# A change to a kernel

A Trainium2 kernel in Tile for eight cores. Each change is traced through the code before it is run; then its result is given, and at the end why.

## The inputs

From the reference program:

~~~python
D_MODEL = 1024
BATCH = 1
SEQ = 512
DEPTH = 2
HEAD_DIM = 64
HEADS_PER_GROUP = 4
GROUP_WIDTH = HEADS_PER_GROUP * HEAD_DIM
N_MIXERS = 4
D_MIX = N_MIXERS * GROUP_WIDTH
MLA_Q_RANK = 192
MLA_KV_RANK = 128
MLA_NOPE_DIM = HEAD_DIM
MLA_ROPE_DIM = 32
MLA_V_DIM = HEAD_DIM
ROPE_THETA = 10000.0
Q_BLOCK = 128
MOBA_BLOCK = 256
MOBA_TOPK = 3
MOBA_Q_CHUNK = 32
CONV_WIDTH = 31
NUM_BUCKETS = 32
MAX_DISTANCE = 1024
NORM_EPS = 1e-6
COLS_MLA = MLA_Q_RANK + MLA_KV_RANK + MLA_ROPE_DIM
COLS_SB = 3 * GROUP_WIDTH
COLS_MOBA = 3 * GROUP_WIDTH
COLS_CONV = 2 * GROUP_WIDTH
COLS_GATE = D_MIX
D_IN_PROJ = COLS_MLA + COLS_SB + COLS_MOBA + COLS_CONV + COLS_GATE
SPLITS = [COLS_MLA, COLS_MLA + COLS_SB, COLS_MLA + COLS_SB + COLS_MOBA,
          COLS_MLA + COLS_SB + COLS_MOBA + COLS_CONV]
kernel_name = "hymba_mla_stickbreak_moba_conformer"
_drawn_inputs = setup_float32
def setup_float32(seed: int = 0) -> dict:
    key = jax.random.key(0)
    ks = jax.random.split(key, 16)
    f32 = jnp.float32
    def nrm(k, shape, fan_in):
        return jax.random.normal(k, shape, f32) * (fan_in ** -0.5)
    def gain(k, shape):
        return 1.0 + 0.05 * jax.random.normal(k, shape, f32)
    return {
        "x": jax.random.normal(ks[0], (BATCH, SEQ, D_MODEL), f32),
        "pre_norm_g": gain(ks[1], (DEPTH, D_MODEL)),
        "w_in": nrm(ks[2], (DEPTH, D_MODEL, D_IN_PROJ), D_MODEL),
        "mla_q_norm_g": gain(ks[3], (DEPTH, MLA_Q_RANK)),
        "mla_w_uq": nrm(ks[4], (DEPTH, MLA_Q_RANK, HEADS_PER_GROUP * (MLA_NOPE_DIM + MLA_ROPE_DIM)), MLA_Q_RANK),
        "mla_kv_norm_g": gain(ks[5], (DEPTH, MLA_KV_RANK)),
        "mla_w_ukv": nrm(ks[6], (DEPTH, MLA_KV_RANK, HEADS_PER_GROUP * (MLA_NOPE_DIM + MLA_V_DIM)), MLA_KV_RANK),
        "rel_bias": 0.2 * jax.random.normal(ks[7], (NUM_BUCKETS, HEADS_PER_GROUP), f32),
        "conv_dw_w": nrm(ks[8], (DEPTH, CONV_WIDTH, GROUP_WIDTH), CONV_WIDTH),
        "conv_dw_b": 0.02 * jax.random.normal(ks[9], (DEPTH, GROUP_WIDTH), f32),
        "conv_ln_g": gain(ks[10], (DEPTH, GROUP_WIDTH)),
        "conv_ln_b": 0.02 * jax.random.normal(ks[11], (DEPTH, GROUP_WIDTH), f32),
        "conv_pw_w": nrm(ks[12], (DEPTH, GROUP_WIDTH, GROUP_WIDTH), GROUP_WIDTH),
        "conv_pw_b": 0.02 * jax.random.normal(ks[13], (DEPTH, GROUP_WIDTH), f32),
        "w_out": nrm(ks[14], (DEPTH, D_MIX, D_MODEL), D_MIX),
        "post_norm_g": gain(ks[15], (DEPTH, D_MODEL)),
    }
def setup_float32(seed=0):
    import zlib
    import numpy as np
    out = dict(_drawn_inputs(seed))
    spreads = {}
    factors = {'mla_q_norm_g': 6.989,
     'mla_kv_norm_g': 3.938,
     'conv_ln_b': 3.807,
     'conv_dw_b': 2.779,
     'conv_pw_b': 3.793}
    for name, (base, spread) in spreads.items():
        noise = np.random.default_rng([zlib.crc32(name.encode()), seed]).standard_normal(out[name].shape)
        drawn = base * np.exp(spread * noise) if base else spread * noise
        out[name] = __import__('jax').numpy.asarray(drawn.astype(out[name].dtype))
    for name, factor in factors.items():
        out[name] = (out[name] * factor).astype(out[name].dtype)
    return out
def setup_inputs():
    return {k: jnp.asarray(v).astype(jnp.bfloat16) for k, v in setup_float32(0).items()}
~~~

## The kernel

This version passes the check below. Parts that the changes do not touch are left out, as marked.

~~~python
import contextlib
import math
import types
import numpy as np
import concourse.bass as bass
from concourse import mybir
from concourse.replica_groups import get_cc_xor_peer_info, get_hbm_peer
BF = mybir.dt.bfloat16
F32 = mybir.dt.float32
F32R = mybir.dt.float32r
ACT = mybir.ActivationFunctionType
OP = mybir.AluOpType
AX = mybir.AxisListType
GROUPS = [list(range(8))]
EPS = 1e-6
NEG = -30000.0
ORDERS = ((
    "K1 K kT xk CV cem ce Q qT xg xx V vsm xv cast lq kmr UQ VM KN vml qm km r12 qmr SM nmb Pb zcm XS x4 "
    "zc TAP cvs Db G CT csrc tc MS nma Pa sp CUM gem ge MT aT PTbA PTbD bst crs sg cn PVO PVS ST oas2 "
    "oas1 to Da AT cv2 PTaA PTaD csem cse GC gecm PVM gec sT obs tm W PW sgc OP1 yc ym OP2 OP3 "
), (
    "K1 K kT xk CV cem ce Q qT xg xx V vsm xv lq kmr UQ VM KN vml qm km r12 qmr SM nmb Pb zcm XS x4 zc "
# ... lines 23 to 25 left out
BUCKET_STARTS = [1, 2, 3, 4, 5, 6, 7, 8, 9, 10, 11, 12, 13, 14, 15, 16,
                 21, 27, 35, 46, 59, 77, 99, 128, 166, 216, 280, 363, 470]
def input_shard_spec():
    return {"x": (None, ("core_a", "core_b", "hbm"), None)}
def bf16_array(a):
    import ml_dtypes
    return np.asarray(a, np.float32).astype(ml_dtypes.bfloat16)
# ... lines 33 to 81 left out
def kernel(tc, ins, outs):
# ... lines 83 to 88 left out
    bvec = nc.dram_tensor("bias_vec", [4096], BF)
# ... lines 90 to 94 left out
    with tc.sbuf_pool(name="sb", bufs=1) as sb, \
            tc.psum_pool(name="ps", bufs=1) as pp, contextlib.ExitStack() as stack:
        def st(name, shape, dt=BF):
            return sb.tile(shape, dt, name=name)
        def tmp(name, shape, dt=BF):
            return sb.tile(shape, dt, name=name, tag=name)
        def bank(b, dt=F32):
            return pp.tile([128, 512 if dt == F32 else 1024], dt, name=f"bank{b}", tag=f"b{b}")
        def order(inst, after, sync=True):
            cls = mybir.DependencyClass.Sync if sync else mybir.DependencyClass.NoSync
            tc.add_manual_dep(inst.ins, after.ins.name,
                              mybir.DependencyInfo(cls, mybir.DependencyReason.DATA), reason="order")
        def load(out, in_, after=None, eng=None):
            d = (eng or nc.sync).dma_start(out=out, in_=in_)
            if after is not None:
                order(d, after)
            return d
        class InOrder:
            def __init__(self, eng):
                self.eng, self.last = eng, None
            def follow(self, inst):
                if self.last is not None:
                    order(inst, self.last, sync=False)
                self.last = inst
                return inst
            def __getattr__(self, name):
                call = getattr(self.eng, name)
                return lambda *a, **k: self.follow(call(*a, **k))
# ... lines 123 to 131 left out
        cb = st("cb", [128, 1280])
        anti = cb[:, 0:128]
        neg_tri, neg_one = cb[:, 128:256], cb[:, 256:384]
        sb_mask = cb[:, 384:640].rearrange("p (k q) -> p k q", k=2)
        ml_mask = cb[:, 640:896]
        far_to_own, own_to_far = cb[:, 896:1024], cb[:, 1024:1152]
        picks = cb[:, 1152:1280].rearrange("p (o t c) -> p o t c", o=2, t=2)
        cf = st("cf", [128, 320], F32)
        junkw = st("junkw", [128, 512])
        x4 = st("x4", [128, 544])
        epst = st("epst", [128, 1], F32)
        pool.memset(junkw[:], 0.0)
        pair = st("pair", [128, 128], F32)
        vec.tensor_copy(pair[:], pair_b)
        def warm(n):
            w = bank(7)
            for _ in range(n):
                pe.matmul(w[:], junkw[:, 0:128], junkw[:], start=True, stop=True)
        warm(6)
        gpre = st("gpre", [128, 2, 512])
        gpost = st("gpost", [128, 2, 512])
        def load_gain(t, src, l, after=None):
            for half in range(2):
                a = src[l:l + 1, 512 * half:512 * half + 512]
                load(out=t[64 * half:64 * half + 64, l], in_=bass.AP(
                    tensor=a.tensor, offset=a.offset, ap=[[0, 64], [1, 512]]), after=after,
                     eng=nc.sync if after or not half else nc.scalar)
        load_gain(gpre, ins["pre_norm_g"], 0)
        nc.scalar.preload_act_table_set("natural_log_exp_and_others")
        def load_gains(after):
            for half in range(2):
                a = ins["post_norm_g"][:, 512 * half:512 * half + 512]
                load(out=gpost[64 * half:64 * half + 64], in_=bass.AP(
                    tensor=a.tensor, offset=a.offset, ap=[[0, 64], [1024, 2], [1, 512]]), after=after)
            load_gain(gpre, ins["pre_norm_g"], 1, after)
        dwraw = st("dwraw", [32, 2, 32])
        oh = sb.tile([33, 1024], BF, name="oh", tag="yn")
        relb = st("relb", [33, 4])
        vec.memset(relb[32:33, :], NEG)
        wms = [st(f"wm{l}", [128, 8, 384]) for l in range(2)]
        wqkvs = [st(f"wqkv{l}", [128, 8, 3, 2, 64]) for l in range(2)]
        wcs = [st(f"wc{l}", [128, 8, 2, 64]) for l in range(2)]
        wghs = [st(f"wgh{l}", [128, 8, 3, 64]) for l in range(2)]
        wgcs = [st(f"wgc{l}", [128, 8, 256]) for l in range(2)]
        wos = [st(f"wo{l}", [128, 8, 1024]) for l in range(2)]
        def wi(l):
            return w_in[l].rearrange("(c p) n -> p c n", p=128)
        def load_wm(l, after=None):
            wm = wms[l]
            load(out=wm[:, :, 0:352], in_=wi(l)[:, :, 0:352], after=after)
        def swap_wm(l):
            wm = wms[l]
            pool.tensor_copy(wm[:, :, 352:368], wm[:, :, 336:352])
            pool.tensor_copy(wm[:, :, 368:384], wm[:, :, 320:336])
        def load_qkv(l, i, after=None):
            for m in range(2):
                d = load(out=wqkvs[l][:, :, i, m, :],
                         in_=wi(l)[:, :, bass.ds(352 + 768 * m + 256 * i + sh * 64, 64)], after=after)
            return d
        def load_wc(l, after=None):
            for i in range(2):
                d = load(out=wcs[l][:, :, i, :], in_=wi(l)[:, :, bass.ds(1888 + 256 * i + sh * 64, 64)],
                         after=after)
            return d
        def load_wg(l, after=None):
            for m in range(3):
                load(out=wghs[l][:, :, m], in_=wi(l)[:, :, bass.ds(2400 + 256 * m + sh * 64, 64)], after=after)
        def load_wgc(l, after=None):
            load(out=wgcs[l][:], in_=wi(l)[:, :, 3168:3424], after=after)
        def load_wo(l, after, parts=range(4)):
            for n in parts:
                if n < 2:
                    load(out=wos[l][64 * n:64 * n + 64, 0:4, :],
                         in_=w_out[l][256 * n + 256:256 * n + 512].rearrange("(h d) n -> d h n", d=64),
                         after=after)
                else:
                    c, row = ((6, 768), (4, 0))[n - 2]
                    load(out=wos[l][:, c:c + 2, :],
                         in_=w_out[l][row:row + 256].rearrange("(c p) n -> p c n", p=128), after=after)
        load_wm(0)
        load_qkv(0, 1)
        glat = st("glat", [128, 2, 3])
        load(out=cf[:], in_=cf_dram[bass.ds(spid, 1)].rearrange("o p n -> (o p) n"))
        pool.memset(x4[:, 0:32], 0.0)
        pool.memset(epst[:], EPS)
        load(out=relb[0:32, :], in_=ins["rel_bias"][:, :], eng=nc.gpsimd)
        load(out=oh[:], in_=oh_dram[:, :], eng=nc.gpsimd)
        load(out=glat[:, :, 0], in_=ins["mla_q_norm_g"][:, 0:128].rearrange("o p -> p o"), eng=nc.gpsimd)
        load(out=glat[0:64, :, 1], in_=ins["mla_q_norm_g"][:, 128:192].rearrange("o p -> p o"), eng=nc.gpsimd)
        load(out=glat[:, :, 2], in_=ins["mla_kv_norm_g"][:, :].rearrange("o p -> p o"), eng=nc.gpsimd)
        load(out=dwraw[0:31], in_=ins["conv_dw_w"][:, :, bass.ds(ppid * 32, 32)].rearrange("l t c -> t l c"),
             eng=nc.gpsimd)
        load(out=dwraw[31:32], eng=nc.gpsimd,
             in_=ins["conv_dw_b"][:, bass.ds(ppid * 32, 32)].rearrange("(o l) c -> o l c", o=1))
        uqa = st("uqa", [128, 2, 96])
        uqb = st("uqb", [64, 2, 96])
        uq = ins["mla_w_uq"]
        ukv = st("ukv", [128, 2, 128])
        bv = sb.tile([4, 1024], BF, name="bv", tag="ge")
        hank = st("hank", [128, 2, 2, 128])
        lnp = st("lnp", [128, 2, 2, 2])
        lnpf = st("lnpf", [128, 2, 2, 2], F32)
        wpw = st("wpw", [128, 2, 2, 256])
        pwb = st("pwb", [128, 2, 2])
        def bias_table():
            for i in range(2):
                ps = bank(5 + i)
                pe.matmul(ps[0:4, :], relb[:], oh[:, 512 * i:512 * i + 512], start=True, stop=True)
                act.copy(bv[:, 512 * i:512 * i + 512], ps[0:4, :])
            act.dma_start(out=bvec[:].rearrange("(h n) -> h n", h=4), in_=bv[:])
        def load_hank(after):
            for half in range(2):
                for pb in range(4):
                    a = bvec[bass.ds(sh * 1024 + 64 * pb + (64 - 64 * shf if half else 32), 1)]
                    load(out=hank[32 * pb:32 * pb + 32, half].rearrange("p j (r a) -> p (j r) a", a=32),
                         in_=bass.AP(tensor=a.tensor, offset=a.offset, ap=[[1, 32], [64, 8], [1, 32]]),
                         after=after)
        def load_mla(after):
            load(out=uqa[:], in_=uq[:, 0:128, bass.ds(sh * 96, 96)].rearrange("l r n -> r l n"), after=after)
            load(out=uqb[:], in_=uq[:, 128:192, bass.ds(sh * 96, 96)].rearrange("l r n -> r l n"), after=after)
            load(out=ukv[:], in_=ins["mla_w_ukv"][:, :, bass.ds(sh * 128, 128)].rearrange("l r n -> r l n"),
                 after=after)
        def load_small(after):
            small = [(lnp[:, n], src.rearrange("l (c p) -> p l c", p=128))
                     for n, src in enumerate((ins["conv_ln_g"], ins["conv_ln_b"]))]
            small.append((pwb[:], ins["conv_pw_b"].rearrange("l (c p) -> p l c", p=128)))
            small.append((wpw[:].rearrange("p l c n -> p (l c) n"),
                          ins["conv_pw_w"].rearrange("l (c p) n -> p (l c) n", p=128)))
            for out, in_ in small:
                load(out=out, in_=in_, after=after)
        ident_r = st("ident_r", [128, 128], F32R)
        vec.tensor_copy(ident_r[:], ident)
        ones = st("ones", [128, 128])
        vec.memset(ones[:], 1.0)
        ones15 = st("ones15", [128, 128])
        vec.memset(ones15[:], 1.5)
        wuqa = st("wuqa", [128, 2, 128], F32R)
        wuqb = st("wuqb", [64, 2, 128], F32R)
        wukv = st("wukv", [128, 2, 128], F32R)
        def cast_mla():
            for dst, src in ((wuqa, uqa), (wuqb, uqb)):
                pool.tensor_copy(dst[:, :, 0:96], src[:])
                pool.tensor_copy(dst[:, :, 96:112], src[:, :, 80:96])
                pool.tensor_copy(dst[:, :, 112:128], src[:, :, 64:80])
            pool.tensor_copy(wukv[:], ukv[:])
        dwts = [st(f"dwt{l}", [128, 9], F32) for l in range(2)]
        wdw = [st(f"wdw{l}", [128, 8, 32]) for l in range(2)]
        def taps_table():
            ps = bank(3)
            for l in range(2):
                for r in range(4):
                    pe.matmul(ps[32 * r:32 * r + 32, 9 * l:9 * l + 9], dwraw[:, l, :],
                              ip[0:32, 256 + 9 * r:265 + 9 * r], start=True, stop=True,
                              tile_position=(0, 32 * r))
            for l in range(2):
                vec.tensor_copy(dwts[l][:], ps[:, 9 * l:9 * l + 9])
            for l in range(2):
                pool.tensor_tensor(wdw[l][:], ip[:, 292:324].unsqueeze(1).to_broadcast([128, 8, 32]),
                                   dwts[l][:, 0:8].unsqueeze(2).to_broadcast([128, 8, 32]), OP.mult)
        def rsqrt(out, in_):
            act.activation(out, in_, ACT.Ln, bias=epst[0:out.shape[0], :])
            act.activation(out, out, ACT.Exp, scale=-0.5)
        def rstd_pair(name, ss):
            ps = bank(3)
            pe.matmul(ps[:, 0:1], pair[:], ss, start=True, stop=True)
            r = tmp(name, [128, 1], F32)
            rsqrt(r[:], ps[:, 0:1])
            return r
        def sum_squares(name, src):
            junk = tmp("sqjunk", [128, 512])
            ss = tmp(name, [128, 1], F32)
            act.activation(junk[:], src, ACT.Square, accum_out=ss[:])
            return ss
        hgs_all = [[st(f"hg{l}{i}", [128, 4, 8, 32]) for i in range(2)] for l in range(2)]
        lgs = [st(f"lg{l}", [128, 3, 8, 64], F32R) for l in range(2)]
        cgs = [st(f"cg{l}", [64, 8, 32]) for l in range(2)]
        obgs = [st(f"obg{l}", [64, 8, 32]) for l in range(2)]
        oags = [st(f"oag{l}", [128, 8, 32]) for l in range(2)]
        ktps = [st(f"ktp{l}", [128, 256]) for l in range(2)]
        xgps = [st(f"xgp{l}", [128, 128]) for l in range(2)]
        vsps = [st(f"vsp{l}", [128, 2, 2, 64]) for l in range(2)]
        xalls = [st(f"xall{i}", [128, 8, 256]) for i in range(2)]
        every = hgs_all[0] + hgs_all[1] + lgs + cgs + obgs + oags + ktps + xgps + vsps + xalls
        evt = st("evt", [1, 24])
        cc = stack.enter_context(
            tc.collective(replica_groups=GROUPS, shared_outs=[t[:] for t in every], sems=20))
        slots = list(cc.sems)
        def broadcast(dst, src, pattern, how):
            recv = slots.pop(0)
            with tc.high_priority():
                inc = cc.remote_dma_broadcast_einops(dst, src, remote_sem=recv, **{how: pattern})
                pool.follow(cc.last_trigger)
                cc.wait_inc(recv, inc, acquire=[dst])
                e = pool.memset(evt[0:1, len(slots):len(slots) + 1], 0.0)
            return e
        def exchange(dst, src):
            recv = slots.pop(0)
            for arm in tc.SwitchCoreId([mybir.EngineType.Pool], n=128):
                peer = get_hbm_peer(arm.pa)
                cc.remote_dma(dst, src, remote_sem=recv, pid=peer.peer_pid,
                              routing_id=peer.peer_routing_id, dma_engine_mask=peer.peer_dma_mask)
            cc.wait_inc(recv, 16, acquire=[dst])
        stats = [st(f"stat{q}", [128, 4], F32) for q in range(2)]
        vec.memset(stats[1][:], 0.0)
        wrow = [4 * (k % 2) + k // 2 for k in range(8)]
        def mm(*a, **k):
            k["skip_group_check"] = True
            return pe.matmul(*a, **k)
        def sig_min(e, v):
            vec.tensor_scalar(e, v, -40.0, None, OP.max)
        def sig_act(e):
            act.activation(e, e, ACT.Exp, scale=-1.0)
            act.activation(e, e, ACT.Ln, bias=1.0)
            act.activation(e, e, ACT.Exp, scale=-1.0)
        def times(out, a, b):
            vec.tensor_tensor(out, a, b, OP.mult)
        xcur = xb[:]
        for l in range(2):
            wm, wqkv, wc, wgh, wgc, wo = wms[l], wqkvs[l], wcs[l], wghs[l], wgcs[l], wos[l]
            if l == 0:
                junk = tmp("yg", [128, 512], F32)
                act.activation(junk[:], xcur, ACT.Square, accum_out=stats[0][:, 3:4])
                rstd = rstd_pair("prs", stats[0][:, 3:4])
                bias_table()
                warm(1)
            h = tmp("h", [128, 512], F32R)
            tps = (bank(2), bank(4))
            hgs = hgs_all[l]
            hts = []
            htl = tmp("htl", [128, 8, 64])
            halves = [slice(256 * i, 256 * i + 256) for i in range(2)]
            for cols in halves:
                vec.scalar_tensor_tensor(h[:, cols], xcur[:, cols], rstd[:], gpre[:, l, cols],
                                               OP.mult, OP.mult)
            for i, cols in enumerate(halves):
                for j in (2 * i, 2 * i + 1):
                    mm(tps[i][:, 128 * (j % 2):128 * (j % 2) + 128], h[:, 128 * j:128 * j + 128], ident_r[:],
                       start=True, stop=True)
                ht8 = st(f"ht{l}{i}", [128, 4, 4, 64])
                ht = ht8[:, :, 0, :]
                (act.copy if i else vec.tensor_copy)(
                    ht, tps[i][:, 0:256].rearrange("p (c r) -> p c r", c=4))
                vec.tensor_copy(ht8[:, :, 1:4, :], ht.unsqueeze(2).to_broadcast([128, 4, 3, 64]))
                e_h = broadcast(hgs[i][:], ht8[:].rearrange("p c h (f a) -> p c (h f) a", f=2),
                                "R p c S a -> S p c R a", how="rearrange")
                hts.append(ht)
            for i in range(2):
                vec.tensor_tensor(
                    htl[:, 4 * i:4 * i + 4], tps[i][:, 0:256].rearrange("p (c r) -> p c r", c=4),
                    hts[i], OP.subtract)
            def own(k):
                return hts[k // 4][:, k % 4, :]
            def full(k):
                return hgs[k // 4], k % 4
            if l == 0:
                swap_wm(0)
                warm(2)
            sg, sgc = tmp("sg", [128, 384]), tmp("sgc", [128, 128])
            gec = tmp("gec", [128, 128], F32)
            def gate_mm(b):
                gcp = bank(b)
                for o in range(2):
                    for k in range(8):
                        mm(gcp[:, 64 * o:64 * o + 64], wgc[:, wrow[k], 128 * o:128 * o + 128], own(k),
                           start=k == 0, stop=k == 7)
                return gcp
            lat = bank(6)
            latv = lat[:, 0:192].rearrange("p (s r) -> p s r", s=3)
            pieces = ((0, 0, 0, 128), (2, 0, 192, 320), (1, 0, 128, 192), (1, 64, 320, 384))
            for n in range(2):
                for s, p0, c0, c1 in pieces:
                    p1 = p0 + c1 - c0
                    for k in range(8):
                        mm(latv[p0:p1, s, :], wm[:, wrow[k], c0:c1], htl[:, k, :] if n else own(k),
                           start=n == 0 and s == 0 and k == 0, stop=k == 7 and n == 1,
                           tile_position=(0, p0))
            lsq = tmp("lsq", [128, 3, 64])
            act.activation(lsq[:], latv, ACT.Square)
            warm(1)
            lst = bank(4)
            mm(lst[:, 0:64], ones[:], lsq[:, 0, :], start=True, stop=False)
            mm(lst[:, 0:64], ones[0:64, :], lsq[0:64, 1, :], start=False, stop=True)
            mm(lst[:, 64:128], ones15[:], lsq[:, 2, :], start=True, stop=True)
            if l == 0:
                taps_table()
                load_wc(0, after=e_h)
                load_qkv(0, 0, after=e_h)
                load_mla(e_h)
                load_qkv(0, 2, after=e_h)
            lrs = tmp("lrs", [128, 2, 64], F32)
            lts = st(f"lts{l}", [128, 3, 64], F32R)
            pool.memset(lts[96:128, 1, :].bitcast(F32), 0.0)
            k1 = tmp("k1", [96, 64], F32)
            k2 = tmp("k2", [96, 64], F32)
            vec.tensor_tensor(k1[64:96, :], latv[64:96, 1, :], cf[64:96, 0:64], OP.mult)
            vec.tensor_tensor(k2[64:96, :], latv[96:128, 1, :], cf[96:128, 0:64], OP.mult)
            vec.tensor_tensor(lts[64:96, 1, :], k1[64:96, :], k2[64:96, :], OP.add)
            act.activation(lrs[:].rearrange("p s r -> p (s r)"), lst[:, 0:128], ACT.Ln,
                                 bias=epst[:], scale=1.0 / 192)
            act.activation(lrs[:], lrs[:], ACT.Exp, scale=-0.5)
            for s, n, r in ((0, 128, 0), (1, 64, 0), (2, 128, 1)):
                vec.scalar_tensor_tensor(lts[0:n, s, :], latv[0:n, s, :], glat[0:n, l, s:s + 1],
                                               lrs[0:n, r, :], OP.mult, OP.mult)
            lg = lgs[l]
            e_l = broadcast(lg[:], lts[:], "R p s a -> S p s R a", how="repeat")
            if l == 0:
                load(out=cb[:], in_=cb_src[:, :], after=e_l)
                load_hank(e_l)
                load_wg(0, e_l)
                load_small(e_l)
                load_wgc(0, after=e_l)
                load_gains(e_l)
                load_wo(0, e_l, (0,))
            else:
                load_wg(1, e_l)
                load_qkv(1, 2, after=e_l)
                load_wgc(1, after=e_l)
                load_wo(1, e_l, (0,))
            lgq = tmp("lgq", [128, 2, 8, 32], F32R)
            class Softmax:
                def __init__(self, tag):
                    self.tag = tag
                def maxes(self):
                    self.nm = tmp(f"nm{self.tag}", [128, 2], F32)
                    for t, s in enumerate(self.s):
                        vec.tensor_reduce(self.nm[:, t:t + 1], s, AX.X, OP.max, negate=True)
                def exps(self):
                    self.rs = tmp(f"rs{self.tag}", [128, 2], F32)
                    self.P = tmp(f"P{self.tag}", [128, 768])
                    for t, (s, lo, n) in enumerate(zip(self.s, (0, 256), (256, 512))):
                        act.activation(self.P[:, lo:lo + n], s, ACT.Exp,
                                       bias=self.nm[:, t:t + 1], accum_out=self.rs[:, t:t + 1])
                def norm(self):
                    vec.reciprocal(self.rs[:], self.rs[:])
                    self.D = tmp(f"D{self.tag}", [128, 2, 128])
                    vec.tensor_tensor(self.D[:], ident.unsqueeze(1).to_broadcast([128, 2, 128]),
                                      self.rs[:].unsqueeze(2).to_broadcast([128, 2, 128]), OP.mult)
                def transposes(self, banks):
                    P, D = self.P, self.D
                    self.pa, self.pb = bank(banks[0]), bank(banks[1])
                    for kb in range(2):
                        mm(self.pa[:, 256 * kb:256 * kb + 128], P[:, 128 * kb:128 * kb + 128], D[:, 0, :],
                           start=True, stop=True)
                        mm(self.pa[:, 256 * kb + 128:256 * kb + 256], P[:, 256 + 128 * kb:384 + 128 * kb],
                           D[:, 1, :], start=True, stop=True)
                    for kb in range(2, 4):
                        mm(self.pb[:, 128 * (kb - 2):128 * (kb - 1)], P[:, 256 + 128 * kb:384 + 128 * kb],
                           D[:, 1, :], start=True, stop=True)
                    self.PT = tmp(f"PT{self.tag}", [128, 768])
                def copy_a(self):
                    act.copy(self.PT[:, 0:512], self.pa[:])
                def copy_b(self):
                    vec.tensor_copy(self.PT[:, 512:768], self.pb[:, 0:256])
            def pv(b, v, PT):
                o = bank(b)
                for kb in range(4):
                    for t in range(2):
                        if kb < 2:
                            src = PT[:, 256 * kb + 128 * t:256 * kb + 128 * t + 128]
                        elif t:
                            src = PT[:, 256 + 128 * kb:384 + 128 * kb]
                        else:
                            continue
                        mm(o[64 * t:64 * t + 64, 0:128], v(kb), src, start=kb == 0,
                           stop=kb == (3 if t else 1), tile_position=(0, 64 * t))
                return o
            def gated(dst, o, m):
                for t in range(2):
                    times(dst[:, 4 * t:4 * t + 4].rearrange("p s a -> p (s a)"), o[64 * t:64 * t + 64, 0:128],
                          sg[64 * t:64 * t + 64, 128 * m:128 * m + 128])
            v = types.SimpleNamespace()
            moba, mla = Softmax("b"), Softmax("a")
            kT, qT = st(f"kT{l}", [128, 256]), tmp("qT", [128, 256])
            ce, xg = tmp("ce", [128, 128], F32), st(f"xg{l}", [128, 128])
            ktp, xgp, vsp = ktps[l], xgps[l], vsps[l]
            zns = (512, 256)
            zcs = [tmp(f"zc{i}", [128, n], F32) for i, n in enumerate(zns)]
            sps = [tmp(f"sp{i}", [128, n]) for i, n in enumerate(zns)]
            km, qm = tmp("km", [96, 512], F32R), tmp("qm", [96, 256], F32R)
            r1, r2 = tmp("r1", [96, 256], F32), tmp("r2", [96, 256], F32)
            vml, vsm = tmp("vml", [128, 4, 64]), st(f"vsm{l}", [128, 2, 2, 64])
            cvs, aT = tmp("cvs", [128, 128]), tmp("aT", [128, 768])
            ge = tmp("gate", [128, 384], F32)
            bst, bag, crs = tmp("bst", [64, 6], F32), tmp("bag", [64, 2], F32), tmp("crs", [64, 1], F32)
            cn = tmp("cn", [64, 256])
# ... lines 517 to 525 left out
            def zreg(kb, t):
                if kb < 2:
                    return v.z[0][:, 256 * kb + 128 * t:256 * kb + 128 * t + 128]
                return v.z[1][:, 128 * (kb - 2):128 * (kb - 2) + 128]
            def spreg(kb, t):
                if kb < 2:
                    return sps[0][:, 256 * kb + 128 * t:256 * kb + 128 * t + 128]
                return sps[1][:, 128 * (kb - 2):128 * (kb - 2) + 128]
            class Step:
                def K1():
                    v.kps = bank(2)
                    keys(range(4))
                def K():
                    keys(range(4, 8))
                def kT():
                    act.copy(kT[:], v.kps[:, 0:256])
                def xk():
                    exchange(ktp[:], kT[:])
                def xx():
                    exchange(xgp[:], xg[:])
                def xv():
                    exchange(vsp[:], vsm[:])
                def lq():
                    pool.tensor_copy(lgq[:], lg[:, 0:2, :, bass.ds(phf * 32, 32)])
                def Q():
                    v.qps = getattr(v, "qps", None) or bank(3)
                    for k in range(8):
                        hg, kk = full(k)
                        mm(v.qps[:, 0:256], wqkv[:, wrow[k], 0].rearrange("p m d -> p (m d)"),
                           hg[:, kk], start=k == 0, stop=k == 7)
                def qT():
                    act.mul(qT[:], v.qps[:, 0:256], 0.125)
                def CV():
                    v.cp = bank(4)
                    for i in (1, 0):
                        for k in range(8):
                            hg, kk = full(k)
                            for t in range(2):
                                mm(v.cp[64 * t:64 * t + 64, 128 * i:128 * i + 128], wc[:, wrow[k], i, :],
                                   hg[:, kk, 4 * t:4 * t + 4, :], start=k == 0, stop=k == 7,
                                   tile_position=(0, 64 * t))
                def cem():
                    sig_min(ce[:], v.cp[:, 128:256])
                def ce():
                    sig_act(ce[:])
                def xg():
                    times(xg[:], v.cp[:, 0:128], ce[:])
                def SM():
                    v.z = (bank(0), bank(1))
                    moba.s = (bank(5)[:, 0:256], bank(6)[:])
                    def keyt(kb, p0):
                        return (ktp if kb % 2 else kT)[p0:p0 + 64, 128 * (kb // 2):128 * (kb // 2) + 128]
                    def sb(kb):
                        out, t0 = (v.z[0][:, 256 * kb:256 * kb + 256], 0) if kb < 2 else (zreg(kb, 1), 128)
                        mm(out, keyt(kb, 0), qT[0:64, t0:256], start=kb in (0, 2), stop=False,
                           tile_position=(0, 0))
                    def mo(kb):
                        for t in range(kb // 2, 2):
                            mm(moba.s[t][:, 128 * kb:128 * kb + 128], qT[64:128, 128 * t:128 * t + 128],
                               keyt(kb, 64), start=kb == 0, stop=False, tile_position=(64, 0))
# ... lines 586 to 590 left out
                    for t in (1, 0):
                        mm(moba.s[t], anti, hank[:, :, 1 - t:2, :].rearrange("p h j x -> p j h x"),
                           start=False, stop=True)
                def zcm():
                    for zc, z, n in zip(zcs, v.z, zns):
                        vec.tensor_scalar(zc[:], z[:, 0:n], 30.0, None, OP.min)
                def zc():
                    for zc in zcs:
                        act.activation(zc[:], zc[:], ACT.Exp)
                        act.activation(zc[:], zc[:], ACT.Ln, bias=1.0)
                def sp():
                    for sp, zc, z, n in zip(sps, zcs, v.z, zns):
                        vec.tensor_tensor(sp[:], z[:, 0:n], zc[:], OP.max)
                nmb, Pb, Db = moba.maxes, moba.exps, moba.norm
                def UQ():
                    v.ups = getattr(v, "ups", None) or bank(3)
                    mm(v.ups[:, 0:256], wuqa[:, l, :], lgq[:, 0], start=True, stop=False)
                    mm(v.ups[:, 0:256], wuqb[:, l, :], lgq[0:64, 1], start=False,
                       stop=True)
                def KN():
                    v.knp = bank(2)
                    mm(v.knp[:], wukv[:, l, :], lg[:, 2], start=True, stop=True)
                def VM():
                    v.ups = getattr(v, "ups", None) or bank(3)
                    for t in range(4):
                        mm(v.ups[:, 256 + 64 * t:320 + 64 * t],
                           lg[:, 2, 2 * t:2 * t + 2, :].rearrange("p r a -> p (r a)"),
                           wukv[:, l, 64:128], start=True, stop=True)
                def kmr():
                    pool.tensor_copy(km[64:96, :].rearrange("p (r a) -> p r a", r=8), lg[64:96, 1])
                def km():
                    act.copy(km[0:64, :], v.knp[0:64, :])
                def qm():
                    act.mul(qm[0:64, :], v.ups[0:64, 0:256], 96 ** -0.5)
                def r12():
                    vec.tensor_tensor(r1[64:96, :], v.ups[64:96, 0:256], cf[64:96, 64:320], OP.mult)
                    vec.tensor_tensor(r2[64:96, :], v.ups[96:128, 0:256], cf[96:128, 64:320], OP.mult)
                def qmr():
                    vec.tensor_tensor(qm[64:96, :], r1[64:96, :], r2[64:96, :], OP.add)
                def vml():
                    vec.tensor_copy(vml[:], v.ups[:, 256:512].rearrange("p (t d) -> p t d", t=4))
                def XS():
                    v.xs = bank(4)
                    mm(v.xs[:, 0:4], junkw[:, 0:128], junkw[:, 0:4], start=True, stop=False)
                    for data, far in ((xg, 0), (xgp, 1)):
                        for off in range(2):
# ... lines 637 to 649 left out
                def x4():
                    vec.tensor_copy(x4[:, 32:544], v.xs[:])
                def TAP():
                    v.cv = bank(4)
                    for g in range(8):
                        for j in range(4):
                            c0 = 32 + 128 * j - 4 * g
                            mm(v.cv[32 * j:32 * j + 32, 0:128], wdw[l][:, g, :], x4[:, c0:c0 + 128],
                               start=g == 0, stop=g == 7, tile_position=(0, 32 * j))
                def cvs():
                    act.activation(cvs[:], v.cv[:, 0:128], ACT.Identity, bias=dwts[l][:, 8:9])
                def CT():
                    v.ctp = bank(4, BF)
                    for i in range(2):
                        pe.transpose(v.ctp[0:64, 128 * i:128 * i + 128], cvs[:, 64 * i:64 * i + 64], ident)
                def csrc():
                    vec.tensor_copy(
                        csrc[:].rearrange("p (j i) c -> p i j c", i=2),
                        v.ctp[0:64, 0:256].rearrange("p (i j c) -> p i j c", i=2, j=4))
                def cast():
                    cast_mla()
                def tc():
                    e = broadcast(cg[:], csrc[:], "R p S a -> S p R a", how="rearrange")
                    if l == 0:
                        load_wo(0, e, (1, 2, 3))
                    else:
                        load_wo(1, e, (1, 2, 3))
                def V():
                    v.qps = getattr(v, "qps", None) or bank(3)
                    for t in range(2):
                        for k in range(8):
                            hg, kk = full(k)
                            mm(v.qps[:, 256 + 128 * t:384 + 128 * t],
                               hg[:, kk, 4 * t:4 * t + 4, :].rearrange("p r a -> p (r a)"),
                               wqkv[:, wrow[k], 2].rearrange("p m d -> p (m d)"), start=k == 0, stop=k == 7)
                def vsm():
                    vec.tensor_copy(vsm[:].rearrange("p t m d -> p (t m d)"), v.qps[:, 256:512])
                def MS():
                    mla.s = (bank(3)[:, 0:256], bank(2)[:])
                    for t, s in enumerate(mla.s):
                        mm(s, qm[:, 128 * t:128 * t + 128], km[:, 0:256 + 256 * t], start=True, stop=False)
                        mm(s[:, 256 * t:256 * t + 256], ident, ml_mask, start=False, stop=True)
                nma, Pa, Da = mla.maxes, mla.exps, mla.norm
                def CUM():
                    za, zb = v.z
                    mm(za[:, 0:256], neg_tri, sps[0][:, 0:256], start=False, stop=False)
                    mm(za[:, 0:256], far_to_own, sps[0][:, 256:512], start=False, stop=False)
                    mm(za[:, 256:512], neg_tri, sps[0][:, 256:512], start=False, stop=False)
                    mm(za[:, 256:512], own_to_far, sps[0][:, 0:256], start=False, stop=False)
                    for kb in range(2):
                        for k2 in (2, 3):
                            mm(zreg(kb, 1), neg_one, spreg(k2, 1), start=False, stop=k2 == 3)
                    mm(zb[:, 0:256], neg_tri, sps[1][:], start=False, stop=False)
                    mm(zb[:, 0:128], far_to_own, sps[1][:, 128:256], start=False, stop=True)
                    mm(zb[:, 128:256], own_to_far, sps[1][:, 0:128], start=False, stop=True)
                def aT():
                    act.activation(aT[:, 0:512], v.z[0][:], ACT.Exp)
                    act.activation(aT[:, 512:768], v.z[1][:, 0:256], ACT.Exp)
                def MT():
                    moba.transposes((6, 5))
                PTbA, PTbD = moba.copy_a, moba.copy_b
                def AT():
                    mla.transposes((2, 3))
                PTaA, PTaD = mla.copy_a, mla.copy_b
                def G():
                    v.gp = bank(7)
                    for m in (1, 2, 0):
                        for k in range(8):
                            for t in range(2):
                                mm(v.gp[64 * t:64 * t + 64, 128 * m:128 * m + 128], wgh[:, wrow[k], m],
                                   full(k)[0][:, full(k)[1], 4 * t:4 * t + 4, :], start=k == 0, stop=k == 7,
                                   tile_position=(0, 64 * t))
                def gem():
                    sig_min(ge[:], v.gp[:, 0:384])
                def ge():
                    sig_act(ge[:])
                def sg():
                    times(sg[:], v.gp[:, 0:384], ge[:])
                def PVS():
                    v.osb = pv(0, lambda kb: values(kb, 0), aT)
                def PVO():
                    v.omo = pv(6, lambda kb: values(kb, 1), moba.PT)
                def PVM():
                    v.oml = pv(1, lambda kb: vml[:, kb, :], mla.PT)
                def oas1():
                    gated(oas[0:64], v.osb, 1)
                def oas2():
                    gated(oas[64:128], v.omo, 2)
                def to():
                    broadcast(oag[:], oas[:], "R p S a -> S p R a", how="rearrange")
                def obs():
                    gated(obs[:], v.oml, 0)
                def tm():
                    e = broadcast(obg[:], obs[:], "R p S a -> S p R a", how="rearrange")
                    if l == 0:
                        load_wm(1, after=e)
                        load_qkv(1, 1, after=e)
                        load_qkv(1, 0, after=e)
                        load_wc(1, after=e)
                        swap_wm(1)
                def bst():
                    vec.bn_stats(bst[:], cgf)
                    vec.bn_aggr(bag[:], bst[:])
                def crs():
                    rsqrt(crs[:], bag[:, 1:2])
                def cn():
                    vec.tensor_scalar(cn[:], cgf, bag[:, 0:1], crs[:], OP.subtract, OP.mult)
                    if l == 0:
                        vec.tensor_copy(lnpf[:], lnp[:])
                def ST():
                    v.stp = bank(4, BF)
                    for c in range(2):
                        pe.transpose(v.stp[:, 64 * c:64 * c + 64], cn[:, 128 * c:128 * c + 128],
                                     ident[0:64, 0:64])
                def cv2():
                    for c in range(2):
                        vec.tensor_scalar(cv2[:, c, :], v.stp[:, 64 * c:64 * c + 64], lnpf[:, 0, l, c:c + 1],
                                          lnpf[:, 1, l, c:c + 1], OP.mult, OP.add)
                def csem():
                    sig_min(cse[:], cv2f)
                def cse():
                    sig_act(cse[:])
                def sT():
                    pool.tensor_tensor(sT[:].rearrange("p c r -> p (c r)"), cv2f, cse[:], OP.mult)
                def GC():
                    v.gcp = gate_mm(6)
                def gecm():
                    sig_min(gec[:], v.gcp[:, 0:128])
                def gec():
                    sig_act(gec[:])
                def sgc():
                    times(sgc[:], v.gcp[:, 0:128], gec[:])
                def PW():
                    v.pw = bank(4)
                    for o in range(2):
                        for c in range(2):
                            mm(v.pw[:, 64 * o:64 * o + 64], wpw[:, l, c, 128 * o:128 * o + 128], sT[:, c, :],
                               start=c == 0, stop=c == 1)
                def yc():
                    for o in range(2):
                        vec.scalar_tensor_tensor(yc[:, o, :], v.pw[:, 64 * o:64 * o + 64], pwb[:, l, o:o + 1],
                                                 sgc[:, 64 * o:64 * o + 64], OP.add, OP.mult)
                def ym():
                    obv = obg[:].rearrange("p (g o f) a -> p g o (f a)", g=2, o=2)
                    for o in range(2):
                        vec.tensor_copy(ym[64 * o:64 * o + 64], obv[:, :, o, :])
                def OP1():
                    v.yps = (bank(2), bank(5))
                    out_proj(0, 4)
                def OP2():
                    out_proj(4, 6)
                def OP3():
                    out_proj(6, 8)
                def W():
                    warm(2)
            def values(kb, m):
                return (vsp if kb % 2 else vsm)[:, kb // 2, m, :]
            def keys(ks):
                for k in ks:
                    hg, kk = full(k)
                    mm(v.kps[:, 0:256], wqkv[:, wrow[k], 1].rearrange("p m d -> p (m d)"), hg[:, kk],
                       start=k == 0, stop=k == 7)
            def out_proj(lo, hi):
                for q in range(2):
                    for n in range(lo, hi):
                        y, c = chunks[n]
                        for half in range(2):
                            c0 = 512 * half + 256 * q
                            mm(v.yps[q][64 * half:64 * half + 64, 0:256], y, wo[:, c, c0:c0 + 256],
                               start=n == 0, stop=n == 7, tile_position=(0, 64 * half))
            for name in ORDERS[l].split():
                if "." in name:
                    name, part = name.split(".")
                getattr(Step, name)()
            yps = v.yps
            junks = [tmp(f"sqjunk{n}", [128, 256]) for n in range(3)]
            yg = tmp("yg", [128, 512], F32)
            def squares(src, q, c):
                act.activation(junks[c // 2][:], src, ACT.Square, accum_out=stats[q][:, c:c + 1])
            def scaled(q):
                vec.tensor_tensor(yg[:, halves[q]], yps[q][:, 0:256], gpost[:, l, halves[q]], OP.mult)
                if l == 0:
                    vec.tensor_tensor_reduce(junks[2][:], yg[:, halves[q]], xcur[:, halves[q]], 2.0, 0.0,
                                             OP.mult, OP.add, stats[q][:, 1:2])
            def pooled(c0, c1, b=3):
                ps = bank(b)
                for q in range(2):
                    mm(ps[:, 0:c1 - c0], pair[:], stats[q][:, c0:c1], start=q == 0, stop=q == 1)
                return ps
            scaled(0)
            squares(yps[1][:, 0:256], 1, 0)
            scaled(1)
            squares(yps[0][:, 0:256], 0, 0)
            warm(3)
            sp_ = pooled(0, 1)
            r = tmp("yr", [128, 1], F32)
            if l == 0:
                for q in range(2):
                    squares(yg[:, halves[q]], q, 2)
                rsqrt(r[:], sp_[:, 0:1])
                warm(1)
                sp_ = pooled(1, 4, 4)
                warm(6)
                spc = tmp("spc", [128, 3], F32)
                vec.tensor_copy(spc[:], sp_[:, 0:3])
                spe = tmp("spe", [128, 1], F32)
                vec.tensor_scalar(spe[:], spc[:, 2:3], EPS, None, OP.add)
                tt = tmp("ytt", [128, 1], F32)
                vec.scalar_tensor_tensor(tt[:], spc[:, 1:2], r[:], spc[:, 0:1], OP.mult, OP.add)
                rstd = tmp("yrstd", [128, 1], F32)
                act.activation(rstd[:], tt[:], ACT.Ln, bias=spe[:], scale=r[:])
                act.activation(rstd[:], rstd[:], ACT.Exp, scale=-0.5)
            else:
                rsqrt(r[:], sp_[:, 0:1])
            xn = st(f"xn{l}", [128, 512], F32 if l == 0 else BF)
            for cols in halves:
                vec.scalar_tensor_tensor(xn[:, cols], yg[:, cols], r[:], xcur[:, cols], OP.mult, OP.add)
            xcur = xn[:]
        finals = [slots.pop(0) for _ in range(2)]
        for arm in tc.SwitchCoreId([mybir.EngineType.Pool, mybir.EngineType.SP]):
            rank = arm.logical % 8
            first = arm.logical - rank
            peers = [get_cc_xor_peer_info(first + r, r, node_id_4=arm.node_id_4) for r in range(8)]
            to = peers[rank]
            for i in range(2):
                cc.remote_dma(xalls[i][:, rank, :], xcur[:, 256 * i:256 * i + 256], remote_sem=finals[i],
                              pid=to.peer_pid, routing_id=to.peer_routing_id, dma_engine_mask=to.peer_dma_mask)
            if rank == 0:
                for i in range(2):
                    cc.wait_inc(finals[i], sum(p.peer_dma_mask.bit_count() for p in peers), acquire=[xalls[i][:]])
                    for half in range(2):
                        lo = 512 * half + 256 * i
                        nc.sync.dma_start(out=outs[0][0][:, lo:lo + 256].rearrange("(r p) d -> p r d", p=64),
                                          in_=xalls[i][64 * half:64 * half + 64])
~~~

## The check

Each version is built for the chip and then run in the instruction-level simulator with its race detector on. The run must end, and the outputs must be finite and agree with the reference within bounds. A version can fail by a data race, a semaphore race, a deadlock, NaN or inf, wrong values, a read of memory that it has not written, or a refusal by the build. The simulator fills memory that was never written with NaN and refuses most reads of bytes that still belong to an earlier tile. Tile gives a tile its slot at its first write; tiles of one tag take their slots in the order in which the code first writes them, while other ready work may be reordered; a deadlock over slots is found when the kernel is built.

## Change 1, to the kernel above

~~~diff
--- before.py
+++ after.py
@@ -314,12 +314,13 @@
         every = hgs_all[0] + hgs_all[1] + lgs + cgs + obgs + oags + ktps + xgps + vsps + xalls
         evt = st("evt", [1, 24])
         cc = stack.enter_context(
-            tc.collective(replica_groups=GROUPS, shared_outs=[t[:] for t in every], sems=20))
+            tc.collective(replica_groups=GROUPS, shared_outs=[t[:] for t in every], sems=21))
         slots = list(cc.sems)
+        local = slots.pop()
         def broadcast(dst, src, pattern, how):
             recv = slots.pop(0)
             with tc.high_priority():
-                inc = cc.remote_dma_broadcast_einops(dst, src, remote_sem=recv, **{how: pattern})
+                inc = cc.remote_dma_broadcast_einops(dst, src, remote_sem=recv, local_sem=local, **{how: pattern})
                 pool.follow(cc.last_trigger)
                 cc.wait_inc(recv, inc, acquire=[dst])
                 e = pool.memset(evt[0:1, len(slots):len(slots) + 1], 0.0)
@@ -328,7 +329,7 @@
             recv = slots.pop(0)
             for arm in tc.SwitchCoreId([mybir.EngineType.Pool], n=128):
                 peer = get_hbm_peer(arm.pa)
-                cc.remote_dma(dst, src, remote_sem=recv, pid=peer.peer_pid,
+                cc.remote_dma(dst, src, remote_sem=recv, local_sem=local, pid=peer.peer_pid,
                               routing_id=peer.peer_routing_id, dma_engine_mask=peer.peer_dma_mask)
             cc.wait_inc(recv, 16, acquire=[dst])
         stats = [st(f"stat{q}", [128, 4], F32) for q in range(2)]
~~~

### Trace

1. Hunk 1 raises `sems=20` to `sems=21` and adds `local = slots.pop()`, which takes the last semaphore out of the list. In `broadcast`, `remote_dma_broadcast_einops` gains `local_sem=local`. Hunk 2 gives the `cc.remote_dma` in `exchange` the same argument. No tile, tag, PSUM bank or shape changes. The final `cc.remote_dma` of `xalls` keeps its old arguments.

2. Does the list still hold enough receive semaphores? Per layer, `broadcast` is called for `hgs[i]` twice, for `lg` once, and in `tc`, `to` and `tm`, which makes 6. `exchange` is called in `xk`, `xx` and `xv`, which makes 3. Two layers take 18 and `finals` takes 2, so 20 in all. With 21 made and one popped from the end, 20 remain. The last `pop(0)` leaves the list empty without failing.

3. Is `local` also handed out as a receive semaphore? `slots.pop()` removes entry 20; the `pop(0)` calls give entries 0 to 19, with entries 18 and 19 going to `finals`. Increments on `local` therefore never fill a `cc.wait_inc(recv, inc, ...)`. The receive counts stay as they were: `inc` from each broadcast, 16 per exchange.

4. Do the `evt` columns move? The index is `len(slots)` after the pop. The first broadcast pops from 20 entries and gets column 19, as before. The later columns are the same, the lowest being no less than 2, and the tile is `[1, 24]`. Everything is in bounds and each column is written once.

5. Can the larger request exceed the hardware? The Trainium skill gives 256 semaphores per NeuronCore, and Tile's own clock uses 27. Twenty-one more for the collective are below that, although the total reserved by the runtime is not printed. `GROUPS` and `shared_outs` are unchanged.

6. What does `local` count, and who waits on it? A local semaphore reports the sender's side of a transfer. Eighteen sends raise one semaphore, several perhaps in flight together. The Trainium skill's DMA page warns that a shared semaphore lets a wait for one transfer pass on another's increments. That hazard needs a wait. The printed lines hold `cc.wait_inc` on `recv` and on `finals[i]`, and none on `local`. No threshold can be met by the wrong increment.

7. Was the protection of a source previously carried by something that the explicit semaphore displaces? The sources are `ht8` as `ht{l}{i}`, `lts{l}`, `kT{l}`, `xg{l}` and `vsm{l}`: one name per layer under `bufs=1`, each written for a single send. `ht00` is written in layer 0 and never again; `kT1` is another tile from `kT0`. A later write over bytes still being sent does not arise for them. `csrc`, `oas` and `obs` are declared in the left-out lines 517 to 525, so whether they are per-layer is not shown; the change does not touch their declarations.

8. If those three were reused in layer 1, would an order remain? The layer 1 write of `csrc` follows layer 1 data that comes through `hgs[1]`. Each core sends that only after finishing layer 0, which consumed the `cg` from all peers. That chain of receives was there before and is kept.

9. Can an increment on `local` meet an unordered clear? No printed line clears it. The collective is left through `stack` when the kernel ends, and what it does with its semaphores there is not printed. The last increments come from layer 1's `tm`. The final gather follows those by data on the receiving side: `ym` reads `obg`, then `out_proj`, then `xcur`, then the send. A sender's own local increment is not proved to land before the end by any wait. This is the one open place.

10. Do the increments on `local` change issue order? `pool.follow(cc.last_trigger)` still chains the trigger, and `e` is still chained behind that trigger. In `exchange` every arm of `SwitchCoreId` passes the same `local`, and only one arm runs per core. Each send now updates `local`. If each send adds 16, as the skill states for plain DMA completions, 18 sends give 288; the skill does not state a semaphore's maximum.

11. The data path, receive counts and source tiles stay intact. The riskiest new access is the shared, never-awaited increment on `local`; it is closed by the absence of any wait on it, since `slots.pop()` keeps it out of every `wait_inc`. The remaining danger is a semaphore race at the collective's end, which no printed line establishes. The forecast is a pass, with a semaphore race as the alternative.

Verdict before the run: it passes the check (chance of passing: 66 in 100).

### Result

The version failed with a semaphore race.

~~~text
concourse.bass_interp.WorkerRaceCondition: Worker process crashed during simulation: 2 (exit code 1), 3 (exit code 1), 4 (exit code 1), 5 (exit code 1), 6 (exit code 1), 7 (exit code 1), 8 (exit code 1)
Worker 2 raised bass_rust.SemaphoreRace: Pool (I-9993) clears semaphore 121:collective_20_88 from 288 to 0 but is not ordered after these increments of it, which may then land after it:
Pool (I-235) (incremented it to 16)
Pool (I-243) (incremented it to 32)
Pool (I-364) (incremented it to 48)
Pool (I-435) (incremented it to 64)
Pool (I-613) (incremented it to 80)
Pool (I-760) (incremented it to 96)
Pool (I-1080) (incremented it to 112)
Pool (I-1157) (incremented it to 128)
(The other workers' errors are in this exception's `raised`, and on stderr.)
~~~

## Trying a fix

Step 9 found this. Pool (I-9993) is the clear of `local`, from 288, 18 sends times 16. The eight listed increments reach 128; whether later ones are unordered is not shown. No `cc.wait_inc` announces `local`. One announcement of all 288 avoids racing partial thresholds.

~~~diff
--- before.py
+++ after.py
@@ -867,4 +867,5 @@
                 vec.scalar_tensor_tensor(xn[:, cols], yg[:, cols], r[:], xcur[:, cols], OP.mult, OP.add)
             xcur = xn[:]
+        cc.wait_inc(local, 288, acquire_for_writing=[vsm[:]])
         finals = [slots.pop(0) for _ in range(2)]
         for arm in tc.SwitchCoreId([mybir.EngineType.Pool, mybir.EngineType.SP]):
~~~

Every announced count is waited for at the kernel's end, so the clear should follow all 18 sends. The total 288 leaves no increment uncounted, and no later write of `vsm` asks for it earlier. The risks are that a single late announcement is refused or attached to the wrong point, or that the clear precedes the end wait. The receive slots already rely on such announcements, so a pass is likelier. Chance of passing: 79 in 100.

The patched version passed the check.

The run confirms that announcing all 288 lets the final clear follow the sends; it was not run on a chip. This cures the fault, and the only order shown to be added is that end wait. No wait per send is added: the announcement names layer 1's `vsm` alone, which is not written again, so `local` guards no source against a rewrite. The passing run shows no place that needs that guard.

## Why change 1 failed

The rule comes from the message: a clear must be ordered after every earlier increment of its semaphore. For the slots of `cc.sems`, Tile supplies that order at the kernel's end only for counts that were announced, and a send that raises a slot does not announce it.

In the kernel before the change no `local_sem` was passed, and every `recv` was announced.

In this run the count had already reached its full value when it was cleared. Nothing orders that, so on a chip an increment could land after the clear and leave the semaphore above zero. Nothing in this kernel waits on `local`, so its outputs would not change, and no printed line shows a later user of the semaphore that would be harmed.

The trace in hindsight. Step 9 asked the right question, "Can an increment on `local` meet an unordered clear?", and then left it as "the one open place". Step 11 still named a semaphore race at the collective's end as the remaining danger, but called the increment "closed by the absence of any wait on it" and forecast a pass. That is backwards: absence of a wait rules out a wait met too early, as step 6 says, but it is exactly what leaves the clear unordered. The patched version differs in one announcement and passes.

It was assumed that a semaphore nobody awaits is harmless. Every other slot of `cc.sems` goes through a `cc.wait_inc`; the check's "semaphore race" and the collective's exit through `stack` pointed to the end.

Step 8's receiving chain orders peers' data, not this core's own completions on `local`. Steps 2 and 10 counted correctly, and step 10's doubt about the semaphore's maximum is answered by the message, in which the full count was reached.

To carry over. When a change adds a completion semaphore to collective sends, check that its full count is announced or awaited before the collective ends; a semaphore that no one waits on still has a clear that must follow every increment.
